# A change to a kernel

A Trainium2 kernel in raw Bass. Each change is traced through the code before it is run; then its result is given, and at the end why.

## The inputs

From the reference program:

~~~python
D_MODEL = 1024
BATCH = 1
SEQ = 256
DEPTH = 2
HEAD_DIM = 64
A_HEADS = 8
B_HEADS = 4
C_HEADS = 4
A_WIDTH = A_HEADS * HEAD_DIM
B_WIDTH = B_HEADS * HEAD_DIM
C_WIDTH = C_HEADS * HEAD_DIM
MIX_WIDTH = A_WIDTH + B_WIDTH + C_WIDTH
MOBA_BLOCK = 256
MOBA_TOPK = 3
MOBA_QCHUNK = 128
RET_CHUNK = 256
MLSTM_CHUNK = 128
PAD_MULT = 256
CONV_K = 4
RMS_EPS = 1e-6
HEAD_NORM_EPS = 1e-5
ROPE_BASE = 10000.0
SPLIT_SIZES = [A_WIDTH] * 4 + [B_WIDTH] * 4 + [C_WIDTH] * 5 + [C_HEADS, C_HEADS]
N_IN = sum(SPLIT_SIZES)
DEPTH_2 = 1
GRID_W = 64
D_MIX = D_MODEL
N_Q_HEADS = 8
N_KV_HEADS = 2
GQA_GROUP = N_Q_HEADS // N_KV_HEADS
ATTN_W = N_Q_HEADS * HEAD_DIM
KV_W = N_KV_HEADS * HEAD_DIM
LRU_W = D_MIX - ATTN_W
LRU_BLOCKS = 8
LRU_BW = LRU_W // LRU_BLOCKS
LRU_C = 8.0
CONV_W = 4
CONV_PAD_L = 2
ROPE_THETA = 10000.0
ROPE_HALF = HEAD_DIM // 2
Q_BLOCK = 128
N_EXPERTS = 32
TOP_K = 4
D_FF = D_MODEL
SWIGLU_ALPHA = 1.702
SWIGLU_LIMIT = 7.0
MOE_BLOCK = 256
NORM_EPS = 1e-5
def setup_inputs(seed=0):
    out = dict(first_inputs(seed))
    for name, value in second_inputs(seed + 1).items():
        if name != "x":
            out[name + "_2"] = value
    return out
def setup_inputs(seed=0):
    import zlib
    import numpy as np
    out = dict(_drawn_inputs(seed))
    spreads = {}
    factors = {'b_gate_2': 8.0, 'b_up_2': 24.172, 'b_down_2': 8.0}
    for name, (base, spread) in spreads.items():
        noise = np.random.default_rng([zlib.crc32(name.encode()), seed]).standard_normal(out[name].shape)
        drawn = base * np.exp(spread * noise) if base else spread * noise
        out[name] = __import__('jax').numpy.asarray(drawn.astype(out[name].dtype))
    for name, factor in factors.items():
        out[name] = (out[name] * factor).astype(out[name].dtype)
    return out
~~~

## The kernel

This version passes the check below. Parts that the changes do not touch are left out, as marked.

~~~python
from contextlib import ExitStack
import numpy as np
import concourse.bass as bass
from concourse import mybir
F32 = mybir.dt.float32
I32 = mybir.dt.int32
U32 = mybir.dt.uint32
ALU = mybir.AluOpType
ACT = mybir.ActivationFunctionType
AX = mybir.AxisListType.X
P = 128
D = 1024
# ... lines 13 to 23 left out
T = 32
# ... lines 25 to 28 left out
CAUSAL = 3 * P
# ... lines 30 to 37 left out
GATE_UP_LOADS = [(w, h) for h in range(2) for w in ("w_gate_2", "w_up_2")]
DOWN_LOADS = [("w_down_2", h) for h in range(2)]
EXPERT_TURNS = len(GATE_UP_LOADS) + len(DOWN_LOADS)
# ... lines 41 to 45 left out
LAST_LOAD = E * EXPERT_TURNS - 1
UNUSED = -3.0e38
HIDDEN = 2 * (S // T) - 1
RING = 9
RING_EXPERTS = 3
# ... lines 51 to 55 left out
SHARED_TURN = 7
# ... lines 57 to 71 left out
        at = inward // 2 if inward % 2 == 0 else pairs - 1 - inward // 2
# ... lines 73 to 121 left out
    at, pos = {}, 0
    for k, v in t.items():
        at[k] = (pos, v.shape[1])
        pos += v.shape[1]
    return np.concatenate([v.astype(f) for v in t.values()], 1), at
def build(nc, ins, out):
    consts_at = ins["consts_at"]
    ctx = ExitStack()
    with ctx:
        def sb(name, shape, dt=F32):
            return ctx.enter_context(nc.sbuf_tensor(name, shape, dt))
        def sem(name):
            return ctx.enter_context(nc.semaphore(name))
# ... lines 135 to 140 left out
        const = sb("const", [P, ins["consts"].shape[1]])
# ... lines 142 to 183 left out
        yBC = xn_flat[:, 0:512].rearrange("p (g d) -> p g d", d=HD)
        tmp = xn_flat[:, 512:1024].rearrange("p (g d) -> p g d", d=HD)
        eC = xn_flat[:, 1024:2048].rearrange("p (c n) -> p c n", c=TC)
        def four(a):
            return a.rearrange("p (c s) -> p c s", c=4)
        free_at = consts_at["swap"][0]
        lraw = mem2[:, :].rearrange("p (c s) -> p c s", c=4)
        xc, sq2 = four(mem3[:, 0:4 * S]), four(mem3[:, 4 * S:8 * S])
        flat2 = lambda a: a[:, :, :].rearrange("p c n -> p (c n)")
        gate = [[four(mem1[:, 0:4 * S]), four(mem1[:, 4 * S:8 * S])], [four(flat2(vA)), four(flat2(vgB))]]
        decay2, decay_sq = [agT, eg], [sq2, xc]
        gel = four(xn_flat[:, 0:4 * S])
        lru_w = mem5[:, 0:2048].rearrange("p (u n) -> p u n", u=16)
        p2 = mem5[:, 0:2048].rearrange("p (h n) -> p h n", h=4)
        qk = mem4[:, 0:1280].rearrange("p (c h d) -> p c h d", c=TC, h=Q_HEADS + KV_HEADS)
        v2 = vC[:, :, :, :].rearrange("p c h d -> p (c h d)")[:, 0:2 * P].rearrange("p (c n) -> p c n", c=TC)
        rot1 = xn_flat[:, 1024:1664].rearrange("p (h d) -> p h d", d=HD)
        rot2 = mem2[:, 0:640].rearrange("p (h d) -> p h d", d=HD)
        qkT = const[:, free_at:free_at + 5 * S].rearrange("p (c s) -> p c s", c=5)
        pT2 = const[:, free_at + 5 * S:free_at + 9 * S].rearrange("p (j n) -> p j n", j=2)
        ao = four(xn_flat[:, 4 * S:8 * S])
        sqL, sqA = gate[1][1], sq2
        neg2, sum2, half_b = small[:, 80:88], small[:, 88:96], small[:, 192:208]
        def score_banks(pair):
            return PJ[0:2] if pair == 1 else SC
        SCORES_ARG, ONE_MINUS_ARG = (5, 6, 8, 9), (7, 10)
        EXP_RES, ROOT_RES, SQUARE_RES = (5, 6, 7, 8), (9, 10), (11, 12)
        def lam(i):
            return small[:, 136 + 8 * i:144 + 8 * i]
        n_block0 = sb("n_block0", [1, 1], I32)
        n_blocks, n_first = sb("n_blocks", [P, E], I32), sb("n_first", [P, E], I32)
        n_through, packed = sb("n_through", [P, E], I32), sb("packed", [P, E], I32)
        expert_at = sb("expert_at", [P, E], I32)
        hid_at = sb("hid_at", [P, MAX_BLOCKS], I32)
        at = [0]
        def piece(*shape):
            n = int(np.prod(shape))
            a = mem2[:, at[0]:at[0] + n]
            at[0] += n
            return a if len(shape) == 1 else a.rearrange("p (c n) -> p c n", c=shape[0])
        logits_kept, logits_left = piece(TC, E + TOPK), piece(TC, E + TOPK)
        logits = logits_kept[:, :, 0:E]
        mask, expL, gates = (piece(TC, E) for _ in range(3))
        top, place = piece(TC, 8), piece(TC, E)
        negL, rsum = piece(TC), piece(TC)
        nblk, ncum, packed_high, packed_low = (piece(E) for _ in range(4))
        slot_at, slot_gate = piece(TC, TABLE), piece(TC, TABLE)
        of_expert = piece(TABLE)[0:2 * E, :]
        blocks_of, block_0, block_1, slot_0, mine = (piece(1)[0:2 * E, :] for _ in range(5))
        n_total = sb("n_total", [P, 1], I32)
        in_use = vC[:, :, :, :].rearrange("p c h d -> p (c h d)")
        quarter = [slice(T * q, T * (q + 1)) for q in range(Q)]
        stacked = piece(E)
        w2q = const[:, consts_at["rope_cos"][0]:consts_at["rope_cos"][0] + S]
        spot_bias = const[0:2 * T, free_at:free_at + D]
        gate_bias = K("row_head")[0:2 * T, :]
        up_bias = const[0:2 * T, free_at + 2 * D:free_at + 2 * D + 512]
        FIRST_LANE, NEXT_LANE = [0] * T, [(i + 1) % T for i in range(T)]
        logitsT = mem1[:, 6 * QD:7 * QD]
        gatesT = mem4[0:E, D:D + S]
        placeT = mem4[0:E, D + S:D + 2 * S]
        bias, bdown = const[0:2 * E, free_at:free_at + D], const[2 * E:3 * E, free_at:free_at + D]
        gates_down = const[2 * E:3 * E, free_at + D:free_at + D + S]
        xs_sb, xT, hT_sb, y_sb = (mem1[:, QD * i:QD * (i + 1)] for i in range(4))
        h_sb, g_sb = (mem1[0:2 * T, 512 * i:512 * (i + 1)] for i in (2, 3))
        hT_all = x_mem[:, SLOT:SLOT + HIDDEN * QD]
        u_sb, tanh_g = (const[0:2 * T, free_at + D + 512 * i:free_at + D + 512 * (i + 1)] for i in range(2))
        flat = lambda a: a[:, :, :].rearrange("p c n -> p (c n)")
        selg = flat(cg)[:, 0:TC * P].rearrange("p (c n) -> p c n", c=TC)
        gT = flat(cg)[:, TC * P:TC * P + S]
        sel = in_use[:, 0:TC * T].rearrange("p (c n) -> p c n", c=TC)
        lower, spot_terms, key_row = (in_use[0:2 * E, 128 + E * i:128 + E * (i + 1)] for i in range(3))
        spread, earlier = (in_use[0:E, 128 + E * i:128 + E * (i + 1)] for i in (3, 5))
        at_spot = in_use[0:2 * E, 128 + E * 4:128 + E * 5]
        over_of = in_use[0:2 * E, 128 + 6 * E:128 + 6 * E + S // T]
        key_col, rank, spot = (in_use[0:2 * E, 128 + 6 * E + S // T + i:129 + 6 * E + S // T + i] for i in range(3))
        slots = [ring[:, n, :] for n in range(8)] + [x_mem5[:, 0:SLOT]]
        weight_slot = [slots[n] for n in (4, 1, 2, 3, 6, 7, 8, 0, 5)]
# ... lines 262 to 271 stand in the diff
        OUT = [bank[6], bank[7], bank[2], bank[3]]
        GB, UB, YB, XGB = bank[0], bank[1], bank[4], bank[5]
        HTB, XTB = YB[:, 0:QD], XGB[:, QD:2 * QD]
        LAST_HTB = GB[:, 0:QD]
        x_in, consts_in = [sem(f"x_in{c}") for c in range(TC)], sem("consts_in")
        rows_in = sem("rows_in")
        ident_in = sem("ident_in")
# ... lines 279 to 285 stand in the diff
        xn_ready = sem("xn_ready")
        xw_ready = sem("xw_ready")
        tr_ready, tr_used = sem("tr_ready"), sem("tr_used")
        pj_ready, pj_used = sem("pj_ready"), sem("pj_used")
        sc_ready, sc_used = sem("sc_ready"), sem("sc_used")
        out_ready = sem("out_ready")
        act_arg, act_res = sem("act_arg"), sem("act_res")
        pow_arg, pow_res = sem("pow_arg"), sem("pow_res")
        probs_ready = sem("probs_ready")
        decay_ready, decay_squared = sem("decay_ready"), sem("decay_squared")
        qkC_ready, rotB_ready = sem("qkC_ready"), sem("rotB_ready")
        yC_ready, yB_ready = sem("yC_ready"), sem("yB_ready")
        fills = sem("fills")
        dve_step = sem("dve_step")
        xc_ready, lru_w_in, lru_w_zero = sem("xc_ready"), sem("lru_w_in"), sem("lru_w_zero")
        qk_ready, lru_ready, y2_ready = sem("qk_ready"), sem("lru_ready"), sem("y2_ready")
        bias_in, bdown_in, wr_in = sem("bias_in"), sem("bdown_in"), sem("wr_in")
        mask_ready, gates_ready, count_ready = sem("mask_ready"), sem("gates_ready"), sem("count_ready")
        tables_ready, first_ready, expert_ready = sem("tables_ready"), sem("first_ready"), sem("expert_ready")
        x_used, bias_added, counts_0 = sem("x_used"), sem("bias_added"), sem("counts_0")
        spread_ready, at_spot_ready, earlier_ready = sem("spread_ready"), sem("at_spot_ready"), sem("earlier_ready")
        rows0_turned, hT0_ready, w2q_ready, stacked_ready = (sem(n) for n in ("rows0_turned", "hT0_ready", "w2q_ready", "stacked_ready"))
        logitsT_ready, logitsT_out, exp_ready, zeroed = (sem(n) for n in ("logitsT_ready", "logitsT_out", "exp_ready", "zeroed"))
        out_done = sem("out_done")
        last_in = [sem(f"last_in{c}") for c in range(4)]
        gatesT_ready, slot0_ready, placeT_ready = sem("gatesT_ready"), sem("slot0_ready"), sem("placeT_ready")
        squares_paired, squares_added = sem("squares_paired"), sem("squares_added")
        ex = {n: sem("ex_" + n) for n in
              ("sel", "xs", "xs_out", "xt", "xt_out", "g", "uc", "gc", "eg", "h", "ht", "ht_out", "hs", "y", "y_out", "sum", "added",
               "selg", "gt", "gt_out", "gm", "out", "weighted")}
        bias_turned, spot_bias_ready, bias_row, bias_free = (sem(n) for n in ("bias_turned", "spot_bias_ready", "bias_row", "bias_free"))
        class Steps:
            def __init__(self, eng, s, base=0):
                self.eng, self.s, self.base, self.n = eng, s, base, 0
            def go(self, i):
                i.then_inc(self.s, 1)
                self.n += 1
            def wait(self):
                self.eng.wait_ge(self.s, self.base + self.n)
            def do(self, i):
                self.go(i)
                self.wait()
        param_loads = []
        def param(dst, src):
            param_loads.append((dst, src))
        row_loads = []
        for (key, n), name, pat in zip(ROWS1, ("norm_w", "conv_w", "conv_b"),
                                       ("l (c p) -> (l c) p", "l t (c p) -> (l t c) p", "l (c p) -> (l c) p")):
            r = DEPTH * COL1[key]
            row_loads.append((rows[r:r + DEPTH * n, :], ins[name].rearrange(pat, p=P)))
        for name, key, pat in (("norm1_g_2", "norm1", "(c p) -> c p"), ("conv_w_2", "conv_w", "t (c p) -> (t c) p"),
                               ("conv_b_2", "conv_b", "(c p) -> c p"), ("lru_ba_2", "ba", "d (c p) -> (d c) p"),
                               ("lru_bi_2", "bi", "d (c p) -> (d c) p"), ("lru_lam_2", "lam", "d (c p) -> (d c) p"),
                               ("attn_out_g_2", "attn_g", "(c p) -> c p"), ("lru_out_g_2", "lru_g", "(c p) -> c p"),
                               ("norm2_g_2", "norm2", "(c p) -> c p")):
            src = ins[name][0].rearrange(pat, p=P)
            param(rows[COL2[key]:COL2[key] + src.shape[0], :], src)
        param(hw_all[:, :, 0, :], ins["ret_norm_w"].partition_broadcast(P))
        param(hw_all[:, :, 1, :], ins["mlstm_norm_w"].partition_broadcast(P))
        param(qkw[:, 0, :], ins["q_norm_g_2"][0].partition_broadcast(P))
        param(qkw[:, 1, :], ins["k_norm_g_2"][0].partition_broadcast(P))
        param(brout[:, :], ins["b_router_2"][0].partition_broadcast(P))
        block = ctx.enter_context(nc.Block())
        in_loads = [len([t for t in range(LAYER_TURNS - 1) if t % SLOTS == s]) for s in range(SLOTS)]
        slot_base = [DEPTH * n + 1 for n in in_loads]
        @block.sync
        def _(sp):
            sp.dma_start(x[:, 0, 0:512], ins["x"][0, 0:P, 0:512]).then_inc(x_in[0], 16)
            sp.dma_start(const[:, 0:2 * P], ins["consts"][:, 0:2 * P]).then_inc(ident_in, 16)
            def load(slot, dst, src):
                sp.dma_start(dst, src).then_inc(w_in_slot[slot], 16)
            def load_cols(slot, w, c0, n):
                load(slot, ring[:, slot, 0:KC * n].rearrange("p (k n) -> p k n", n=n),
                     w[:, c0:c0 + n].rearrange("(k p) n -> p k n", p=P))
            def slot_free(turn, l):
                if turn >= SLOTS:
                    sp.wait_ge(pj_ready, l * PJ_L + (PJ_0 + 2 * (turn - SLOTS + 1)))
                elif turn in (3, 4):
                    sp.wait_ge(out_ready, l * OUT_L + (OUT_0 - 4 + turn))
                else:
                    sp.wait_ge(pj_ready, l * PJ_L + [1, 3, 5, 0, 0, 1][turn])
                sp.sem_inc(load_begun, 1)
            for l in range(DEPTH):
                w_in, w_out = ins["w_in"][l], ins["w_out"][l]
                for turn in range(LAYER_TURNS - 1):
                    slot_free(turn, l)
                    if turn < len(IN_GROUPS):
                        load_cols(turn % SLOTS, w_in, *IN_GROUPS[turn])
                    else:
                        load_cols(turn % SLOTS, w_out, 512 * (turn - len(IN_GROUPS)), 512)
                    if l == 0 and turn == 2:
                        sp.dma_start(const[:, 2 * P:], ins["consts"][:, 2 * P:]).then_inc(consts_in, 16)
                    if l == 0 and turn == 3:
                        for dst, src in param_loads:
                            sp.dma_start(dst, src).then_inc(params_in, 16)
                        sp.dma_start(gb_all[:, :, :], ins["gate_bias"].rearrange("l (g h) -> h l g", g=2),
                                     allow_slow_non_contiguous=True).then_inc(params_in, 16)
            for turn in range(BLOCK2_TURNS):
                slot_free(turn, DEPTH)
                if turn < len(IN2_GROUPS):
# ... lines 386 to 391 stand in the diff
                if n < LAST_LOAD:
                    place = place_of(n)
                    sp.dma_start(weight_slot[place], src.rearrange("a (p c) n -> p (a c n)", p=P)).then_inc(expert_in[place], 16)
                    return
                rows_of = src.rearrange("a (p c) n -> p a c n", p=P)
                for c in range(4):
                    sp.dma_start(weight_slot[place_of(n)][:, D * c:D * (c + 1)], rows_of[:, 0, c, :]).then_inc(last_in[c], 16)
            def load_of(n):
                if n < 4:
                    return 0, n
                if n >= E * EXPERT_TURNS - 2:
                    return E - 1, n - E * EXPERT_TURNS + EXPERT_TURNS
                e, at = divmod(n - 4, EXPERT_TURNS)
                return (e + 1, at) if at < 4 else (e, at)
            def free_before_experts(n):
                if n < 4:
                    sp.wait_ge(pj_ready, PJ_0 + DEPTH * PJ_L + [4, 4, 6, 16][n])
                elif n == 9:
                    sp.wait_ge(out_ready, OUT_0 + OUT_L * DEPTH + 4)
                elif n == 8:
                    sp.wait_ge(out_ready, OUT_0 + OUT_L * DEPTH + 5)
                elif n == 4:
                    sp.wait_ge(x_ready, 2 * DEPTH + 6)
                elif n == 5:
                    sp.wait_ge(logitsT_ready, 2)
                else:
                    sp.wait_ge(xn_ready, 2 * DEPTH + 3)
                    sp.wait_ge(x_used, 1)
            for n in EARLY_TURNS:
                free_before_experts(n)
                sp.sem_inc(load_begun, 1)
                e, at = load_of(n)
                load_turn(slice(e, e + 1), at, n)
            sp.wait_ge(expert_ready, 1)
            lightest = sp.value_load(expert_at[0:1, 1:2], min_val=0, max_val=E - 1)
            for n in CHOSEN_TURNS:
                free_before_experts(n)
                sp.sem_inc(load_begun, 1)
                load_turn(bass.ds(lightest, 1), load_of(n)[1], n)
            def reload(one, first_n, turns):
                through, expert = {}, {}
                for n in range(first_n, first_n + turns):
# ... lines 434 to 440 stand in the diff
                    elif at == 4:
                        sp.wait_ge(down_used, through[e])
                    else:
                        sp.wait_ge(ex["y"], through[e] + 1)
                    sp.sem_inc(load_begun, 1)
                    later = SHARED_TURN if n == 0 else n + RING
                    spot, at = load_of(later)
                    if later == SHARED_TURN:
# ... lines 449 to 455 stand in the diff
            sp.wait_ge(count_ready, 4)
            reload(static, 0, 4)
            with sp.Fori(0, rounds) as turn:
                reload(lambda e: bass.ds(turn * RING_EXPERTS + e, 1), 4, round_turns)
            reload(static, 4 + rounds * round_turns, rest)
            for n, (c, h) in enumerate(((1, 0), (1, 1), (0, 1))):
                part = slice(512 * h, 512 * (h + 1))
                sp.wait_ge(xn_ready, 2 * DEPTH + 3 + n + 1)
                sp.dma_start(out[0, P * c:P * (c + 1), part], xn[:, c, part]).then_inc(out_done, 16)
            sp.wait_ge(out_done, 16 * 4)
        @block.gpsimd
        def _(pool):
            def load(dst, src, s):
                pool.dma_start(dst, src).then_inc(s, 16)
            pool.memset(vC[:, :, :, HD:HD + 1], 1.0).then_inc(fills, 1)
            minus_half = small[:, 224:256]
            pool.memset(minus_half, -0.5).then_inc(fills, 1)
            pow_count = [0]
            def power(at, n):
                pow_count[0] += 1
                pool.wait_ge(pow_arg, pow_count[0])
                pool.tensor_tensor(small[:, 32 + at:32 + at + n], small[:, at:at + n], minus_half[:, 0:n],
                                   ALU.pow).then_inc(pow_res, 1)
            def power2(n):
                power(0, n)
            pool.wait_ge(fills, 2)
            for l in range(DEPTH):
                for c in range(TC):
                    power(c, 1)
                if l == 0:
                    load(wr[:, :, :], ins["w_router_2"][0].rearrange("(k p) n -> p k n", p=P), wr_in)
                    load(roww[:, :], ins["final_norm_w"].partition_broadcast(P), roww_in)
                for h in range(2):
                    power(0, 8)
            pool.wait_ge(sc_ready, DEPTH * SC_L)
            pool.memset(lru_w[:, :, :], 0.0).then_inc(lru_w_zero, 1)
            for c in range(TC):
                power(2 * c, 2)
            pool.wait_ge(x_ready, 2 * DEPTH + 4)
            load(roww[:, :], ins["norm2_g_2"][0].partition_broadcast(P), roww_in)
            power2(20)
            pool.wait_ge(y2_ready, 2)
            load(bias[0:E, :], ins["b_gate_2"][0], bias_in)
            load(bias[E:2 * E, :], ins["b_up_2"][0], bias_in)
            load(bdown[:, :], ins["b_down_2"][0], bdown_in)
            for n, sq in enumerate((sqA, sqL)):
                pool.wait_ge(act_res, DEPTH * RES_L + SQUARE_RES[n])
                pool.tensor_tensor(sq[:, 0:2, :], sq[:, 0:2, :], sq[:, 2:4, :], ALU.add).then_inc(squares_paired, 1)
                pool.wait_ge(squares_paired, n + 1)
                pool.tensor_tensor(sq[:, 0, :], sq[:, 0, :], sq[:, 1, :], ALU.add).then_inc(squares_added, 1)
            power2(4)
            power2(2)
            pool.memset(y_sb, 0.0).then_inc(zeroed, 1)
            pool.memset(gT, 0.0).then_inc(zeroed, 1)
            pool.memset(h_sb, 0.0).then_inc(zeroed, 1)
            pool.wait_ge(xn_ready, 2 * DEPTH + 3)
            load(roww[:, :], ins["final_g_2"].partition_broadcast(P), roww_in)
            def next_hidden(j):
                at = pool.value_load(hid_at[0:1, bass.ds(j + 1, 1)], min_val=0, max_val=(HIDDEN - 1) * QD)
                pool.wait_ge(ex["ht_out"], j + 3)
                pool.wait_ge(ex["y"], j + 1)
                pool.tensor_copy(hT_sb, hT_all[:, bass.ds(at, QD)]).then_inc(ex["hs"], 1)
            pool.wait_ge(count_ready, 4)
            blocks = pool.value_load(n_total[0:1, 0:1], min_val=E, max_val=MAX_BLOCKS - 1)
            with pool.Fori(0, blocks) as j:
                next_hidden(j)
            for c in (1, 0):
                power(c, 1)
        @block.scalar
        def _(act):
            A = nc.scalar.activation
            act.dma_start(x[:, 0, 512:D], ins["x"][0, 0:P, 512:D]).then_inc(x_in[0], 16)
            act.dma_start(x[:, 1, :], ins["x"][0, P:2 * P, :]).then_inc(x_in[1], 16)
            for dst, src in row_loads:
                act.dma_start(dst, src).then_inc(rows_in, 16)
            act.wait_ge(fills, 2)
            A(small[:, 255:256], small[:, 224:225], ACT.Square)
            def half_square(src, c, h, unread, at):
                part = slice(512 * h, 512 * (h + 1))
                return A(unread[:, c, part], src[:, c, part], ACT.Square, scale=D ** -0.5,
# ... lines 536 to 631 left out
            for g, name in enumerate(("lru_wa_2", "lru_wi_2")):
                for d in range(2):
                    for j in range(2):
                        act.dma_start(lru_w[HD * j:HD * (j + 1), 8 * d + 4 * g:8 * d + 4 * g + 4, HD * j:HD * (j + 1)],
                                      ins[name][0, d].rearrange("(c j) i o -> j i c o", j=2)[j]).then_inc(lru_w_in, 16)
# ... lines 637 to 691 left out
            for n, (dst, src) in enumerate(((sqA, ao), (sqL, gate[0][0]))):
                act.wait_ge(act_arg, DEPTH * ARG_L + 11 + n)
                A(dst[:, :, :], src[:, :, :], ACT.Square).then_inc(act_res, 1)
# ... lines 695 to 716 left out
            act.sem_inc(ex["ht_out"], 1)
# ... lines 718 to 725 left out
            act.sem_inc(ex["uc"], 1)
# ... lines 727 to 730 left out
            def turned_hidden(j, src=HTB):
                at = act.value_load(hid_at[0:1, bass.ds(j, 1)], min_val=0, max_val=(HIDDEN - 1) * QD)
                act.wait_ge(ex["ht"], j + 1)
                A(hT_all[:, bass.ds(at, QD)], src, ACT.Copy).then_inc(ex["ht_out"], 1)
# ... lines 735 to 759 left out
        def _(pe):
# ... lines 761 to 780 left out
            pe.sem_inc(pj_ready, PJ_0)
            pe.sem_inc(out_ready, OUT_0)
# ... lines 783 to 792 left out
            for l in range(DEPTH):
# ... lines 794 to 830 left out
                def a_out(pair):
                    b = sc([14, 17, 24, 25][pair])
                    pe.wait_ge(tr_used, l * TR_L + [9, 11, 13, 16][pair])
                    for kc in range(2):
                        for j in range(2):
                            h = 2 * pair + j
                            src = probT[:, j, 0:S] if kc == 0 else probT[:, j, S:CAUSAL]
                            i = mm(b[HD * j:HD * (j + 1), P * kc:S], vA[:, kc, HD * h:HD * (h + 1)], src,
# ... lines 839 to 1034 left out
            def scores2(pair):
                if pair == 1:
                    pe.wait_ge(pj_used, DEPTH * PJ_L + 14)
                elif pair > 1:
# ... lines 1039 to 1112 left out
            assert sums is LB[3]
# ... lines 1114 to 1126 left out
            cols_of = [slice(QD * q, QD * (q + 1)) for q in range(Q)]
# ... lines 1128 to 1131 left out
            def gather(dst):
                for c in range(TC):
                    for q in range(Q):
                        i = mm(pairs_of(dst[quarter[q], 0:QD]), sel[:, c, :], contracted(xn[:, c, :], q), start=(c == 0),
                               stop=(c == TC - 1), skip_group_check=True)
                return i
            def turn_tokens2(dst, src):
                for c in range(2):
                    i = tp(dst[:, P * c:P * (c + 1)], src[:, P * c:P * (c + 1)], ident)
# ... lines 1141 to 1143 left out
            def gate_up_product(gate, up, h, chunks):
                w = [a.rearrange("p (c n) -> p c n", c=4) for a in (gate, up)]
                for c in chunks:
                    at = P * (c % 2) + T * (2 * h + c // 2)
                    for q in range(Q):
                        i = mm(gate_up_bank(q), xT[:, at:at + T], w[q // 2][:, c, 512 * (q % 2):512 * (q % 2 + 1)],
                               start=(h == 0 and c == 0), stop=(h == 1 and c == 3), skip_group_check=True)
                return i
# ... lines 1152 to 1161 left out
            def biases_by_spot():
                for q in range(Q):
                    of = slice(E * (q // 2), E * (q // 2 + 1))
# ... lines 1165 to 1167 left out
            def add_up(turn):
                for q in range(Q):
                    c = (q + turn) % 2
                    half = slice(QD * (q % 2), QD * (q % 2 + 1))
# ... lines 1172 to 1197 left out
            turn_rows(0)
            first_turned = tr_n[0]
            begin_sums(0)
            turn_rows(1)
            pe.wait_ge(wr_in, 16)
            pe.wait_ge(hT0_ready, 1)
            pe.wait_ge(tr_used, first_turned)
            route(0)
            pe.wait_ge(tr_used, tr_n[0])
            route(1)
            pe.wait_ge(stacked_ready, 1)
            for c in range(TC):
                pe.wait_ge(logitsT_out, c + 1)
                turn_logits(c)
            for n in range(1, 3):
                begin_sums(n)
            pe.wait_ge(mask_ready, 1)
            before = K("tri")
            counts, totals = PJ[0], PJ[1]
            mm(counts[:, 0:E], before, mask[:, 0, :], start=True, stop=True)
            mm(counts[:, E:2 * E], ones, mask[:, 0, :], start=True, stop=False, skip_group_check=True)
            mm(counts[:, E:2 * E], before, mask[:, 1, :], start=False, stop=True, skip_group_check=True).then_inc(out_ready, 1)
            mm(totals[:, 0:E], ones, mask[:, 0, :], start=True, stop=False, skip_group_check=True)
            mm(totals[:, 0:E], ones, mask[:, 1, :], start=False, stop=True, skip_group_check=True)
            for m in range(2):
                for c in range(TC):
                    i = mm(totals[E * m:E * (m + 1), E:E + 1], mask[:, c, :], ones[:, 0:1], start=(c == 0),
                           stop=(c == TC - 1), skip_group_check=True)
            i.then_inc(out_ready, 1)
            pe.wait_ge(xn_ready, 2 * DEPTH + 3)
            pe.wait_ge(ex["sel"], 1)
            gather(GB).then_inc(ex["xs"], 1)
            pe.wait_ge(gates_ready, 1)
            b = tr2()
            for c in range(TC):
                i = tp(b[0:E, P * c:P * (c + 1)], gates[:, c, :], ident)
            i.then_inc(tr_ready, 1)
            begin_sums(3).then_inc(x_used, 1)
            pe.wait_ge(spread_ready, 1)
            b = tr2()
            mm(b[0:2 * E, 0:E], ones[0:E, 0:2 * E], spread, start=True, stop=True).then_inc(tr_ready, 1)
            pe.wait_ge(ex["xs_out"], 1)
            turn_tokens2(UB, xs_sb).then_inc(ex["xt"], 1)
            pe.wait_ge(first_ready, 1)
            pe.wait_ge(earlier_ready, 1)
            b = tr2()
            for m in range(2):
                i = mm(b[E * m:E * (m + 1), 0:1], earlier, blocks_of[0:E, :], start=True, stop=True, skip_group_check=True)
            i.then_inc(tr_ready, 1)
            b = tr2()
            for c in range(TC):
                tp(b[0:E, P * c:P * (c + 1)], place[:, c, :], ident)
            pe.wait_ge(at_spot_ready, 1)
            mm(b[0:1, S:S + E], blocks_of[0:E, :], at_spot[0:E, :], start=True, stop=True, skip_group_check=True)
            mm(b[0:1, S + E:S + 2 * E], K("expert_no")[0:E, :], at_spot[0:E, :], start=True, stop=True,
               skip_group_check=True).then_inc(tr_ready, 1)
            pe.wait_ge(bias_in, 32)
            pe.wait_ge(ex["xt_out"], 1)
            biases_by_spot()
            pe.wait_ge(counts_0, 1)
            expert_0 = pe.value_load(n_block0[0:1, 0:1], min_val=1, max_val=S // T)
            pe.wait_ge(zeroed, 3)
            pe.wait_ge(tables_ready, 1)
            pe.wait_ge(placeT_ready, 1)
            b = tr2()
            for n, src in enumerate((placeT, gatesT)):
                for c in range(TC):
                    o = TABLE * (2 * n + c)
                    i = mm(b[:, o:o + TABLE], src[:, P * c:P * (c + 1)], of_expert[0:E, :], start=True, stop=True,
                           skip_group_check=True)
            i.then_inc(tr_ready, 1)
            pe.sem_inc(ex["y"], 1)
            def turn_hidden(dst=HTB):
                for c in range(4):
                    i = tp(dst[:, 2 * T * c:2 * T * (c + 1)], h_sb[:, P * c:P * (c + 1)], ident[0:2 * T, 0:2 * T])
                return i
            def gate_up(downs, j, weights):
# ... lines 1275 to 1281 stand in the diff
                gate_up_product(weights(2), weights(3), 1, range(4)).then_inc(ex["g"], 1)
                pe.wait_ge(ex["y_out"], downs + 1)
                pe.wait_ge(ex["xs_out"], j + 2)
                pe.wait_ge(ex["ht_out"], j + 1)
                pe.wait_ge(ex["h"], j + 1)
                turn_tokens2(XTB, xs_sb).then_inc(ex["xt"], 1)
                turn_hidden().then_inc(ex["ht"], 1)
            def down(last, j, weights, pieces=None):
                pe.wait_ge(ex["selg"], j * TC + TC)
                pe.wait_ge(ex["xt_out"], last + 1)
                pe.wait_ge(ex["gt_out"], j + 1)
                for c in range(TC):
                    i = tp(XGB[:, P * c:P * (c + 1)], selg[:, c, :], ident)
                i.then_inc(ex["gt"], 1)
                pe.wait_ge(ex["y_out"], j + 1)
                pe.sem_inc(banks_clear, 1)
                add_up(0).then_inc(ex["sum"], 1)
                pe.wait_ge(ex["ht_out"], last + 1)
                pe.wait_ge(ex["hs"], j + 1)
                down_product(weights(4), 0).then_inc(down_used, 1)
                pe.wait_ge(ex["sum"], j + 1)
                add_up(1).then_inc(ex["added"], 1)
                down_product(weight_slot[place_of(LAST_LOAD)] if pieces else weights(5), 1, pieces).then_inc(ex["y"], 1)
# ... lines 1305 to 1311 stand in the diff
                before_e = of_e & (PACK_DOWNS - 1)
                downs = ((of_e >> 6) & (S // T - 1)) + 1
                count = (of_e >> 9) + 1
                weights = lambda t: arrived_load(4 + EXPERT_TURNS * at + t, rounds)
                first = before_e + downs
                with pe.Fori(0, count) as b:
                    gate_up(before_e, first + b, weights)
                with pe.Fori(0, downs) as b:
                    down(first + count, before_e + b, weights)
                return first, count
            static = lambda e: slice(e, e + 1)
            pe.wait_ge(spot_bias_ready, 2)
            with pe.Fori(0, expert_0) as b:
                gate_up(0, b, arrived_load)
            pe.wait_ge(count_ready, 5)
            rounds, rest = divmod(E - 1, RING_EXPERTS)
            with pe.Fori(0, BIAS_ROUND) as turn:
                for at in range(RING_EXPERTS):
                    gate_up_then_down(turn * RING_EXPERTS + at + 1, lambda e: bass.ds(e, 1), at, turn)
            summed = table(n_through, static(BIAS_ROUND * RING_EXPERTS - 1), 1, MAX_BLOCKS - 1)
            pe.wait_ge(bdown_in, 16)
            pe.wait_ge(ex["added"], summed)
            pe.sem_inc(banks_clear, 1)
            for c in range(TC):
                for h in range(2):
                    i = mm(OUT[2 * c + h][:, :], gates_down[:, P * c:P * (c + 1)], bdown[:, 512 * h:512 * (h + 1)],
                           start=False, stop=False, skip_group_check=True)
            i.then_inc(bias_added, 1)
            pe.wait_ge(bias_added, 1)
            with pe.Fori(BIAS_ROUND, rounds) as turn:
                for at in range(RING_EXPERTS):
                    gate_up_then_down(turn * RING_EXPERTS + at + 1, lambda e: bass.ds(e, 1), at, turn)
            for at in range(rest):
                last, count = gate_up_then_down(rounds * RING_EXPERTS + at + 1, static, at, rounds)
            blocks = last + count
            pe.wait_ge(ex["gc"], blocks + 1)
            pe.wait_ge(ex["xt_out"], blocks + 1)
            pe.wait_ge(ex["ht_out"], blocks + 1)
            pe.wait_ge(ex["h"], blocks + 1)
            pe.sem_inc(banks_clear, 1)
            turn_hidden(LAST_HTB).then_inc(ex["ht"], 1)
            def arrived_piece(c):
                pe.wait_ge(last_in[c], 16)
            with pe.Fori(0, count) as b:
                down(blocks, last + b, lambda t: arrived_load(E * EXPERT_TURNS - EXPERT_TURNS + t), arrived_piece)
            pe.wait_ge(ex["y_out"], blocks + 1)
            pe.wait_ge(ex["gt_out"], blocks + 1)
            add_up(0).then_inc(ex["sum"], 1)
            pe.wait_ge(ex["sum"], blocks + 1)
            add_up(1).then_inc(ex["out"], 1)
        @block.vector
        def _(v):
            tt, ts, stt = v.tensor_tensor, v.tensor_scalar, v.scalar_tensor_tensor
            def bc(a, n):
                return a.unsqueeze(2).to_broadcast([a.shape[0], a.shape[1], n])
            for c in range(TC):
                v.wait_ge(x_in[c], 16 * (TC - c))
                v.sem_inc(x_ready, 1)
            st = Steps(v, dve_step)
            n_sq, n_pow, n_tr = [0], [0], [1]
            def powered(i):
                i.then_inc(pow_arg, 1)
                n_pow[0] += 1
                v.wait_ge(pow_res, n_pow[0])
            def tr2():
                n_tr[0] += 1
                v.wait_ge(tr_ready, n_tr[0])
                return TR[n_tr[0] % 2]
            def tr2_done(i):
                i.then_inc(tr_used, 1)
            def mean_square(c):
                n_sq[0] += 1
                v.wait_ge(sq_ready, n_sq[0])
                stt(out=small[:, c:c + 1], in0=small[:, 64 + 2 * c:65 + 2 * c], scalar=RMS_EPS,
                    in1=small[:, 65 + 2 * c:66 + 2 * c], op0=ALU.add, op1=ALU.add).then_inc(pow_arg, 1)
            def normalised(c):
                n_pow[0] += 1
                v.wait_ge(pow_res, n_pow[0])
# ... lines 1390 to 1406 left out
            for l in range(DEPTH):
# ... lines 1408 to 1603 left out
                def add(c, h):
                    part = slice(512 * h, 512 * (h + 1))
                    v.wait_ge(out_ready, l * OUT_L + (OUT_0 + 2 * c + h + 1))
                    tt(x[:, c, part], x[:, c, part], PJ[2 * c + h][:, :], ALU.add).then_inc(x_ready if h else xh_ready, 1)
# ... lines 1608 to 1623 left out
            def add_weighted(c, h):
                part = slice(512 * h, 512 * (h + 1))
                add(c, h)
                v.wait_ge(x_ready if h else xh_ready, 2 * (DEPTH + h - 1) + c + 1)
                tt(xn[:, c, part], x[:, c, part], roww[:, part], ALU.mult).then_inc(xw_ready, 1)
# ... lines 1629 to 1752 left out
            def weighted(src, key, chunks, first, ready):
                for n, c in enumerate(chunks):
                    i = ts(yT[:, first + c, :], src[:, c, :], col(key, c), None, ALU.mult)
# ... lines 1756 to 1809 left out
            v.sem_inc(tr_used, 1)
# ... lines 1811 to 1826 left out
            v.sem_inc(tr_used, 1)
            def add_rows(bank, n, at, last=False):
                c, part = n // 2, slice(512 * (n % 2), 512 * (n % 2 + 1))
                i = stt(out=x[:, c, part], in0=bank[:, :], scalar=small[:, at + c:at + c + 1], in1=x[:, c, part], op0=ALU.mult,
# ... lines 1831 to 1904 left out
            v.sem_inc(ex["gc"], 1)
# ... lines 1906 to 1908 left out
            st.do(v.tensor_reduce(spot, spot_terms, AX, ALU.add))
            ts(spread, ident[0:E, 0:E], spot[0:E, :], None, ALU.mult).then_inc(spread_ready, 1)
            ts(at_spot, blocks[0:2 * E, 0:E], spot, None, ALU.is_equal).then_inc(at_spot_ready, 1)
# ... lines 1912 to 1916 left out
            v.sem_inc(tr_used, 1)
            b = tr2()
            ts(earlier, b[0:E, 0:E], spot[0:E, :], None, ALU.is_gt).then_inc(earlier_ready, 1)
            v.wait_ge(earlier_ready, 1)
            v.sem_inc(tr_used, 1)
# ... lines 1922 to 1929 left out
            v.sem_inc(tr_used, 1)
# ... lines 1931 to 1940 left out
            v.sem_inc(tr_used, 1)
# ... lines 1942 to 1948 left out
            v.sem_inc(ex["gt_out"], 1)
            v.sem_inc(ex["y_out"], 1)
            v.sem_inc(ex["h"], 1)
# ... lines 1952 to 1967 left out
            def expert_biases(rows_done):
# ... lines 1969 to 1971 left out
                v.sem_inc(bias_free, 1)
                v.stream_shuffle(spot_bias, spot_bias, NEXT_LANE).then_inc(bias_row, 1)
            def gate_up(j, step, rows_done):
# ... lines 1975 to 1978 left out
                for c in range(TC):
                    i = ts(sel[:, c, :], iota[:, 0:T], slot_at[:, c, bass.ds(j + 2, 1)], None, ALU.is_equal)
# ... lines 1981 to 1995 left out
                assert st2.n == A_STEPS, f"A_STEPS = {st2.n}"
            def down(j):
# ... lines 1998 to 2000 left out
                for c in range(TC):
                    i = ts(selg[:, c, :], iota, slot_at[:, c, bass.ds(j + 1, 1)], slot_gate[:, c, bass.ds(j + 1, 1)], ALU.is_equal,
# ... lines 2003 to 2009 left out
            count = number(n_block0, slice(0, 1), 1, S // T)
# ... lines 2011 to 2014 left out
            with v.Fori(1, E) as e:
                v.wait_ge(bias_row, e * 3)
                v.sem_inc(bias_free, 1)
                expert_biases(e * 3)
                before_e = number(n_first, bass.ds(e - 1, 1), 0, MAX_BLOCKS - 2)
                downs = number(n_blocks, bass.ds(e - 1, 1), 1, S // T)
                first = number(n_first, bass.ds(e, 1), 0, MAX_BLOCKS - 2)
                count = number(n_blocks, bass.ds(e, 1), 1, S // T)
# ... lines 2023 to 2026 left out
            first = number(n_first, slice(E - 1, E), 0, MAX_BLOCKS - 2)
            count = number(n_blocks, slice(E - 1, E), 1, S // T)
# ... lines 2029 to 2035 left out
            def scaled(c, h):
                part = slice(512 * h, 512 * (h + 1))
                ts(xn[:, c, part], xn[:, c, part], small[:, 32 + c:33 + c], None, ALU.mult).then_inc(xn_ready, 1)
            for n in range(4):
# ... lines 2040 to 2042 left out
                c, part = n // 2, slice(512 * (n % 2), 512 * (n % 2 + 1))
                tt(xn[:, c, part], OUT[n][:, :], roww[:, part], ALU.mult).then_inc(ex["weighted"], 1)
# ... lines 2045 to 2073 left out
~~~

## The check

Each version is built for the chip and then run in the instruction-level simulator with its race detector on. The run must end, and the outputs must be finite and agree with the reference within bounds. A version can fail by a data race, a semaphore race, a deadlock, NaN or inf, wrong values, a read of memory that it has not written, or a refusal by the build. The simulator fills memory that was never written with NaN and refuses most reads of bytes that still belong to an earlier tile.

## Change 1, to the kernel above

~~~diff
--- before.py
+++ after.py
@@ -262,10 +262,11 @@
         assert len(weight_slot) == RING
         def place_of(n):
             return SHARED_TURN if n == 0 else n % RING
+        def pieces_of(n):
+            replaced = n - RING
+            return 2 if n == SHARED_TURN or (replaced >= 4 and (replaced - 4) % EXPERT_TURNS == 0) else 1
         def loads_of(n):
-            if n == 0:
-                return 1
-            return n // RING + {0: 0, SHARED_TURN: 2}.get(n % RING, 1)
+            return sum(pieces_of(m) for m in range(n + 1) if place_of(m) == place_of(n))
         bank = [ctx.enter_context(nc.psum_tensor(f"bank{i}", [P, 512], F32)) for i in range(8)]
         PJ, TR, SC = bank[0:4], bank[4:6], bank[6:8]
         LB = [bank[6], bank[7], bank[5], bank[4]]
@@ -279,7 +280,7 @@
         params_in, roww_in = sem("params_in"), sem("roww_in")
         w_in_slot = [sem(f"w_in_slot{i}") for i in range(SLOTS + 2)]
         expert_in = [sem(f"expert_in{i}") for i in range(RING)]
-        half_used, down_used = sem("half_used"), sem("down_used")
+        quarter_used, half_used, down_used = sem("quarter_used"), sem("half_used"), sem("down_used")
         banks_clear = sem("banks_clear")
         load_begun = sem("load_begun")
         x_ready, xh_ready, sq_ready = sem("x_ready"), sem("xh_ready"), sem("sq_ready")
@@ -386,6 +387,11 @@
                     load_cols(turn, ins["w_in_2"][0], *IN2_GROUPS[turn])
                 else:
                     load_cols(turn, ins["w_out_2"][0], 512 * (turn - len(IN2_GROUPS)), 512)
+            def load_part(e, at, n, part):
+                name, h = (GATE_UP_LOADS + DOWN_LOADS)[at]
+                src = ins[name][0, e, 512 * h:512 * (h + 1), :].rearrange("a (p c) n -> p (a c) n", p=P)
+                dst = weight_slot[place_of(n)].rearrange("p (c n) -> p c n", c=4)
+                sp.dma_start(dst[:, part, :], src[:, part, :]).then_inc(expert_in[place_of(n)], 16)
             def load_turn(e, at, n):
                 name, h = (GATE_UP_LOADS + DOWN_LOADS)[at]
                 src = ins[name][0, e, 512 * h:512 * (h + 1), :]
@@ -434,7 +440,10 @@
                     e, at = load_of(n)
                     if e not in through:
                         through[e] = sp.value_load(n_through[0:1, one(e)], min_val=1, max_val=MAX_BLOCKS - 1)
-                    if at < 2:
+                    replaced_at = at
+                    if at == 0:
+                        sp.wait_ge(quarter_used, through[e])
+                    elif at == 1:
                         sp.wait_ge(half_used, through[e])
                     elif at < 4:
                         sp.wait_ge(ex["g"], through[e])
@@ -449,7 +458,14 @@
                         expert[spot] = lightest
                     if spot not in expert:
                         expert[spot] = sp.value_load(expert_at[0:1, one(spot)], min_val=0, max_val=E - 1)
-                    load_turn(bass.ds(expert[spot], 1), at, later)
+                    assert pieces_of(later) == (2 if replaced_at == 0 else 1)
+                    if replaced_at:
+                        load_turn(bass.ds(expert[spot], 1), at, later)
+                        continue
+                    load_part(bass.ds(expert[spot], 1), at, later, slice(0, 2))
+                    sp.wait_ge(half_used, through[e])
+                    sp.sem_inc(load_begun, 1)
+                    load_part(bass.ds(expert[spot], 1), at, later, slice(2, 4))
             static = lambda e: slice(e, e + 1)
             round_turns = RING_EXPERTS * EXPERT_TURNS
             rounds, rest = divmod(E * EXPERT_TURNS - RING - 4, round_turns)
@@ -1275,7 +1291,8 @@
                 pe.wait_ge(ex["gc"], j + 1)
                 pe.wait_ge(ex["uc"], j + 1)
                 pe.wait_ge(ex["xt_out"], j + 1)
-                gate_up_product(weights(0), weights(1), 0, range(4)).then_inc(half_used, 1)
+                gate_up_product(weights(0), weights(1), 0, range(2)).then_inc(quarter_used, 1)
+                gate_up_product(weights(0), weights(1), 0, range(2, 4)).then_inc(half_used, 1)
                 pe.wait_ge(ex["sel"], j + 2)
                 pe.wait_ge(ex["gt_out"], downs + 1)
                 gather(XGB).then_inc(ex["xs"], 1)
@@ -1305,7 +1322,8 @@
             def table(t, one, low, high):
                 return pe.value_load(t[0:1, one], min_val=low, max_val=high)
             def arrived_load(n, rounds=0):
-                pe.wait_ge(expert_in[place_of(n)], (rounds * (RING_EXPERTS * EXPERT_TURNS // RING) + loads_of(n)) * 16)
+                each_round = loads_of(n + RING_EXPERTS * EXPERT_TURNS) - loads_of(n)
+                pe.wait_ge(expert_in[place_of(n)], (rounds * each_round + loads_of(n)) * 16)
                 return weight_slot[place_of(n)]
             def gate_up_then_down(e, one, at, rounds):
                 of_e = table(packed, one(e), 0, PACK_COUNT * (S // T) - 1)
~~~

### Trace

1. The hunks, in order.
 - New `pieces_of(n)`. `loads_of(n)` becomes a sum of pieces over turns of one place.
 - New semaphore `quarter_used`.
 - New `load_part`, moving chunks `part` of one ring slot and adding 16 to `expert_in[place]`.
 - `reload`: the replaced turn `at == 0` now waits on `quarter_used`; `at == 1` stays on `half_used`.
 - `reload`: a turn that replaces `at == 0` is loaded as chunks 0:2, then, after `half_used`, chunks 2:4.
 - PE `gate_up`: the h = 0 product is split into `range(2)` (increments `quarter_used`) and `range(2, 4)` (increments `half_used`).
 - `arrived_load`: the per-round count comes from `loads_of(n + 18) - loads_of(n)`.

2. Which turns have two pieces? With E = 32 and EXPERT_TURNS = 6, LAST_LOAD is 191. `load_of(4 + 6k)` gives at = 0 of expert k + 1, and n = 0 gives at = 0 of expert 0. Turn 0 is replaced by turn 7 (`later = SHARED_TURN`), and 4 by 13, 10 by 19, 16 by 25. `pieces_of`: 7 gives 2; 13 has replaced 4, gives 2; 19 has 10, gives 2; 25 has 16, gives 2; 10, 11, 12 have 1, 2, 3, below 4, give 1; 9 has 0, gives 1. The last replaced turn is 182: rounds, rest = divmod(179, 18) = 9, 17, so the tail covers 166..182. Its last at = 0 turn is 178, whose successor 187 has two pieces. Every printed case satisfies the new assert.

3. Do the early loads match? Turns 0 to 6, 8 and 9 have one piece each, and `load_turn` adds 16 once. Turn 7 shares place 7 with turn 0, so it can only come from `reload`, where the two `load_part` calls add 32. The contents of EARLY_TURNS and CHOSEN_TURNS are left out, but the shared place agrees with the `SHARED_TURN` branch.

4. The last load: turn 191 replaces 182, and (182 - 4) % 6 = 4, so it has one piece. It goes through `load_turn` and its four `last_in` semaphores as before; `load_part` never receives it. 191 % 9 = 2, and no later wait uses that place's count for it.

5. The counts the PE waits for. Place 7: turns 0, 7, 16, 25 add 1, 2, 1, 2. `loads_of(0)` = 1, so the wait is 16. `loads_of(7)` = 3, so 48, after both pieces. For round 1, n = 7 stands for turn 25: each_round = loads_of(25) - loads_of(7) = 3, target (3 + 3) * 16 = 96, and the real sum is 6 * 16 = 96. Place 4: turns 4, 13, 22 give 1, 2, 1 (22 replaces 13, (13 - 4) % 6 = 3). each_round for n = 4 is 3, so turn 22 waits for 64, the real sum 4 * 16.

6. Is each_round constant to the end? The two added turns are n + 9 and n + 18, whose pieces depend on (n - 4) % 6 and (n + 5) % 6, and adding 18 changes neither. Since n starts at 4, the `replaced >= 4` exclusion never falls inside the steady part. For the tail, at = 0 with rounds = 10: n = 4 stands for 184, the start of expert 31, target (10 * 3 + 1) * 16 = 496. Place 4 has turns 4, 13, ..., 184: 21 turns; those with two pieces are 13, 31, 49, ..., 175, that is 10. Sum 31, so 496. For turn 190 (rounds = 0) `loads_of` is the direct sum, and expert 0 uses 0 to 3 with rounds = 0, where the odd each_round of n = 0 is multiplied by zero. The odd case is harmless.

7. Does the early DMA overwrite bytes still read? `gate_up_product` reads `w[q // 2][:, c, ...]` of a "(c n)" view with c = 4, n = 1024. The first half reads elements 0:2048 of each gate slot partition, the second 2048:4096. `load_part` writes `dst[:, 0:2, :]`, exactly elements 0:2048, after `quarter_used >= through[e]`. Each block adds one to `quarter_used`, so the value through[e] is reached on the last block of expert e. Earlier blocks read chunks 2 and 3 too, but those bytes wait for `half_used >= through[e]`. The TensorEngine page of the Trainium skill states that matmuls complete in program order, so the increment on the last matmul of each part covers the earlier ones. No overlap remains.

8. The up slot: `weights(1)` is replaced at at = 1, still after `half_used`, which is attached to the last matmul over chunk 3. Closed.

9. Is the new content laid out alike? The source is "a (p c) n -> p (a c) n" with a of size 1, sliced by c; the whole load uses "p (a c n)". Row 4p + c lands at element 1024c in both. `at` and `later` belong to the new turn, while `replaced_at` was kept before `spot, at = load_of(later)`. Both sides are [128, 2, 1024] fp32, a legal plain DMA on the sync queue, with 128 runs of 8 KiB, far under the descriptor limit.

10. A new wait stands after a release: the second `gate_up_product(weights(0), weights(1), ...)` repeats `wait_ge(expert_in[...])` after `quarter_used` was incremented. SP may then have begun the next DMA, adding to that same semaphore. Can these increments meet the wait? The first call's wait for the same value stands before the matmuls that increment `quarter_used`, and SP issues the DMA only after that. So the value V is complete from the earlier loads before any new increment; the repeated wait is met in every order. Nothing clears the semaphore.

11. Two DMAs on one semaphore: the DMA page of the Trainium skill warns that a partial count with two in flight proves nothing. Pieces one and two can both be in flight, each adding 16. The consumer waits only for the total after both; no printed wait uses the value between. The next turn in that place is issued only after the PE has waited for that total and used the slot. The mixing is harmless.

12. Deadlock: SP stops at `half_used >= through[e]` between the pieces. After `quarter_used`, the PE needs only the two repeated waits, already met, before the second product. It does not need the second piece or any later load. On n = 0, through[0] blocks of expert 0 all come from turns 0 to 3. Closed.

13. PSUM: order stays c outer, q inner; start only at h = 0, c = 0, stop only at h = 1, c = 3. The flags and banks are unchanged. One semaphore is added; the visible names are below the 256 on the core, of which some are reserved. The extra `load_begun` increments only raise that count; no waiter on it is printed.

14. Forecast: counts, bytes and ordering agree in all trips. The riskiest access is the early write of elements 0:2048 while the PE reads 2048:4096 of the same slot, closed by `sp.wait_ge(half_used, through[e])` before the second piece. A slight doubt stays over how the detector views the repeated wait beside new DMA increments. The version is expected to pass.

Verdict before the run: it passes the check (chance of passing: 83 in 100).

### Result

The version passed the check. It also gave the right result on a Trainium2 chip.

## Why change 1 passed

A near version deadlocked:

~~~text
DeadlockException: Deadlock detected!
simulate(): machine quiescent with 41 timeline(s) still parked — deadlock:
  core 0 I-1134: parked on SemWait { wait: SyncWait { sync_type: semaphore, id: 198, ant_name: Some("ex_g"), wait_mode: sem_ge_reg, wait_value: None, wait_reg: Some("Activation_tmp_1131") }, receive_overhead_ns: 4 }
  core 0 I-2888: parked on SemWait { wait: SyncWait { sync_type: semaphore, id: 115, ant_name: Some("expert_in0"), wait_mode: sem_ge_reg, wait_value: None, wait_reg: Some("PE_tmp_2885") }, receive_overhead_ns: 29 }
[cut]
~~~

From that version to this one:

~~~diff
--- before.py
+++ after.py
@@ -264,6 +264,6 @@
             return SHARED_TURN if n == 0 else n % RING
         def pieces_of(n):
-            replaced = 0 if n == SHARED_TURN else n - RING
-            return 2 if replaced == 0 or (replaced >= 4 and (replaced - 4) % EXPERT_TURNS == 0) else 1
+            replaced = n - RING
+            return 2 if n == SHARED_TURN or (replaced >= 4 and (replaced - 4) % EXPERT_TURNS == 0) else 1
         def loads_of(n):
             return sum(pieces_of(m) for m in range(n + 1) if place_of(m) == place_of(n))
~~~

The rule comes from the code: the count that `arrived_load` waits for must equal 16 times the DMAs really issued to that place.

The delicate turn is 9. Place 0 holds no turn 0, because `place_of(0)` is `SHARED_TURN`, so turn 9 is its first load. It is an early turn, moved whole by `load_turn`, and adds 16.

`replaced = n - RING` gives 0 for turn 9. The printed condition returns 2 only for `n == SHARED_TURN` or `replaced >= 4` with the right remainder, so `loads_of(9)` is 1 and the wait is 16.

In the near version `replaced == 0` held for turn 7 and for turn 9 alike. `loads_of(9)` became 2 and the PE asked for 32. Turn 18, the next load of place 0, waits for `ex["y"]`, which that same `down` would raise after using turn 9. The message shows this wait: I-2888 parked on `expert_in0`, with register `PE_tmp_2885`. I-1134, parked on `ex_g`, is likely downstream. The assert in `reload` never tests turn 9, since no reload issues it.

The early overwrite is safe as well: the first piece covers chunks 0:2, and chunks 2:4 follow `sp.wait_ge(half_used, through[e])`. The TensorEngine page states that matmuls complete in program order.

The trace in hindsight. The forecast was right. Step 2 decided it: 9 has replaced 0 and gives 1, while 7 gives 2, which is exactly what the near version confused. Step 3 matched this with one `load_turn` for turn 9. Steps 5 and 6 recount correctly: 48, 96, 64, and 31 loads giving 496. 

Step 3 rested partly on the left-out contents of `EARLY_TURNS` and `CHOSEN_TURNS`. The pass settles, for the checker, the doubt in step 14 over the repeated wait beside new increments of the same semaphore. The chip's right result agrees with the data order but proves no absence of races.

To carry over. When some loads are split into several DMAs on a counted semaphore, list the pieces of every turn, the early loads and a remapped slot included, and compare each wait with the increments really issued; an assert in the reload path does not cover turns loaded elsewhere.
